# A change to a kernel

A Trainium2 kernel in raw Bass. Each change is traced through the code before it is run; then its result is given, and at the end why.

## The inputs

From the reference program:

~~~python
D_MODEL = 1024
BATCH = 1
SEQ = 512
DEPTH = 1
N_HEADS = 8
N_KV = 2
GQ = N_HEADS // N_KV
HD = 64
Q_WIDTH = N_HEADS * HD
KV_WIDTH = N_KV * HD
WINDOW = 128
BLK = 128
N_FGROUPS = 4
FG_DIM = 128
F_WIDTH = N_FGROUPS * FG_DIM
N_BUCKETS = 32
MAX_DIST = 128
D_FF = 2816
EPS = 1e-6
NEG = -1e30
IN_WIDTH = Q_WIDTH + 2 * KV_WIDTH + F_WIDTH + 2 * D_MODEL
kernel_name = "hybrid_window_gqa_fnet_gated_macaron"
_drawn_inputs = setup_inputs
def setup_inputs(seed: int = 0) -> dict:
    key = jax.random.key(seed)
    ks = jax.random.split(key, 20)
    f32 = jnp.float32
    def w(k, shape, fan_in):
        return jax.random.normal(k, shape, f32) * (fan_in ** -0.5)
    def gain(k, shape):
        return 1.0 + 0.02 * jax.random.normal(k, shape, f32)
    return {
        "x": jax.random.normal(ks[0], (BATCH, SEQ, D_MODEL), f32),
        "g_ffn1": gain(ks[1], (DEPTH, D_MODEL)),
        "w_up1": w(ks[2], (DEPTH, D_MODEL, 2 * D_FF), D_MODEL),
        "w_down1": w(ks[3], (DEPTH, D_FF, D_MODEL), D_FF),
        "g_mix": gain(ks[4], (DEPTH, D_MODEL)),
        "w_in": w(ks[5], (DEPTH, D_MODEL, IN_WIDTH), D_MODEL),
        "b_gate": 0.01 * jax.random.normal(ks[6], (DEPTH, 2 * D_MODEL), f32),
        "sink": 0.5 * jax.random.normal(ks[7], (DEPTH, N_HEADS), f32),
        "rel_bias": 0.5 * jax.random.normal(ks[8], (N_BUCKETS, N_HEADS), f32),
        "w_branch_a": w(ks[9], (DEPTH, Q_WIDTH, D_MODEL), Q_WIDTH),
        "w_branch_b": w(ks[10], (DEPTH, F_WIDTH, D_MODEL), F_WIDTH),
        "w_out": w(ks[11], (DEPTH, D_MODEL, D_MODEL), D_MODEL),
        "g_ffn2": gain(ks[12], (DEPTH, D_MODEL)),
        "w_up2": w(ks[13], (DEPTH, D_MODEL, 2 * D_FF), D_MODEL),
        "w_down2": w(ks[14], (DEPTH, D_FF, D_MODEL), D_FF),
        "g_final": gain(ks[15], (D_MODEL,)),
    }
def setup_inputs(seed=0):
    import zlib
    import numpy as np
    out = dict(_drawn_inputs(seed))
    spreads = {}
    factors = {'g_ffn1': 6.11,
     'g_mix': 7.208,
     'b_gate': 64.0,
     'sink': 8.0,
     'g_ffn2': 7.717,
     'g_final': 8.168}
    for name, (base, spread) in spreads.items():
        noise = np.random.default_rng([zlib.crc32(name.encode()), seed]).standard_normal(out[name].shape)
        drawn = base * np.exp(spread * noise) if base else spread * noise
        out[name] = __import__('jax').numpy.asarray(drawn.astype(out[name].dtype))
    for name, factor in factors.items():
        out[name] = (out[name] * factor).astype(out[name].dtype)
    return out
~~~

## The kernel

This version passes the check below. Parts that the changes do not touch are left out, as marked.

~~~python
from contextlib import ExitStack
import numpy as np
import concourse.bass as bass
from concourse import mybir
F32 = mybir.dt.float32
F32R = mybir.dt.float32r
ACT = mybir.ActivationFunctionType
ALU = mybir.AluOpType
P = 128
SEQ, D_MODEL, D_FF = 512, 1024, 2816
N_HEADS, N_KV, HD = 8, 2, 64
GQ = N_HEADS // N_KV
BLK = WINDOW = 128
N_BUCKETS, MAX_DIST = 32, 128
N_FGROUPS, FG_DIM = 4, 128
Q_WIDTH, KV_WIDTH, F_WIDTH = N_HEADS * HD, N_KV * HD, N_FGROUPS * FG_DIM
EPS, NEG = 1e-6, -1e30
DK = D_MODEL // P
FK = D_FF // P
TB = SEQ // P
# ... lines 21 to 39 left out
G_WIN = [g + 2 * DIRECT for g in G_UP]
G_END = G_DOWN[1] + SLOTS * DK
# ... lines 42 to 51 left out
NORM_FFN1, NORM_MIX, NORM_FFN2, NORM_FINAL = range(4)
B_SUM, B_RSTD = [4, 0, 4, 4], [5, 1, 5]
B_F, B_POS, B_COS, B_SIN, B_VT = [4, 5, 6, 7], [4, 5], 6, 7, 3
B_S = 4
B_PT, B_O = [2, 6], 3
B_B = [0, 1, 7]
HALF = SEQ // 2
# ... lines 59 to 61 left out
HK = DK // 2
# ... lines 63 to 65 left out
NHALF = SEQ // 2
TP = TB // 2
# ... lines 68 to 78 stand in the diff
    rel = np.arange(-WINDOW, WINDOW + 1)
    half = N_BUCKETS // 2
# ... lines 81 to 87 left out
def shape_constants():
    n, k = np.arange(NHALF)[:, None], np.arange(NHALF + 1)[None, :]
    turn = 2 * np.pi * ((n * k) % SEQ) / SEQ
    scale = 1.0 / np.sqrt(SEQ * FG_DIM)
# ... lines 92 to 98 left out
    onehot = np.zeros((N_BUCKETS, NREL + 1), np.float32)
# ... lines 100 to 169 left out
def build(nc, io):
# ... lines 171 to 178 left out
    with ExitStack() as ctx:
# ... lines 180 to 182 left out
        def place(name, shape, dt, offset=None):
            here = at[0] if offset is None else offset
            size = int(np.prod(shape[1:])) * 4
            t = nc.alloc_sbuf_tensor_at(name, shape, dt, offset=here)
            if offset is None:
                at[0] = here + (size + 31) // 32 * 32
            return t, here, (size + 31) // 32 * 32
        cos_t, _, _ = place("cos_t", [P, NHALF + 2], F32)
        consts, _, _ = place("consts", [P, ROWS], F32)
        warm, _, _ = place("warm", [P, 2], F32)
# ... lines 193 to 198 stand in the diff
        sdiff, _, _ = place("sdiff", [P, 2, GQ], F32)
        psumr, _, _ = place("psumr", [P, 2, GQ], F32)
        esink, _, _ = place("esink", [P, 2, GQ], F32)
        den, _, _ = place("den", [P, 2, GQ], F32)
        rden, _, _ = place("rden", [P, 2, GQ], F32)
        at[0] = (at[0] + TILE_AT - 1) // TILE_AT * TILE_AT
        xT, _, _ = place("xT", [P, DK * SEQ], F32)
        h_hi, h_at, _ = place("h_hi", [P, DK * SEQ], F32R)
        h_lo, _, _ = place("h_lo", [P, DK * SEQ], F32R)
        t_sum, _, _ = place("t_sum", [P, 8, HK, HALF], F32, h_at)
        t_lo, _, _ = place("t_lo", [P, 7, HK, HALF], F32R, h_at)
        raw, _, _ = place("raw", [P, SLOTS, DK, P], F32)
        w_hi, _, _ = place("w_hi", [P, SLOTS, DK, P], F32R)
        w_lo, _, _ = place("w_lo", [P, SLOTS, DK, P], F32R)
        rstd, _, _ = place("rstd", [P, SEQ], F32)
        ssum, ssum_at, _ = place("ssum", [P, SEQ], F32)
        sq, _, _ = place("sq", [P, 2, SEQ], F32)
# ... lines 216 to 223 stand in the diff
        assert br_at + SEQ * 4 == ua_at + 3 * SEQ * 4
        gate_t, up_t = [ga_t, gb_t], [ua_t, ub_t]
        s_a, _, _ = place("s_a", [P, GQ, 3 * BLK], F32, ssum_at)
        s_b, _, _ = place("s_b", [P, GQ, 3 * BLK], F32, ua_at)
        s_t = [s_a, s_b]
        uv_t, _, _ = place("uv_t", [P, 3, SEQ], F32, ssum_at)
# ... lines 230 to 236 stand in the diff
        a_t, _, _ = place("a_t", [P, FK * SEQ], F32, al_at)
        hf_at = al_at + (FK - 2 * DK) * SEQ * 4
        assert FK - 2 * DK >= DIRECT
        hf_hi, _, _ = place("hf_hi", [P, DK * SEQ], F32R, hf_at)
        hf_lo, _, _ = place("hf_lo", [P, DK * SEQ], F32R, hf_at + DK * SEQ * 4)
        t_hi, _, t_size = place("t_hi", [P, 7, HK, HALF], F32R, act_at)
        raw_b, _, raw_size = place("raw_b", [P, SLOTS, DK, P], F32, act_at + t_size)
# ... lines 244 to 247 left out
        x_rows, _, xr_size = place("x_rows", [P, TB, D_MODEL], F32, act_at)
        gain_rows, gr_at, gr_size = place("gain_rows", [DK, P], F32, h_at)
        table_b, tb_at, tb_size = place("table_b", [N_BUCKETS, N_HEADS], F32, gr_at + gr_size)
        onehot, _, _ = place("onehot", [N_BUCKETS, NREL + 1], F32, tb_at + tb_size)
# ... lines 252 to 257 left out
        kp_hi, _ = reuse("kp_hi", [P, N_KV, SEQ], F32R)
        kp_lo, _ = reuse("kp_lo", [P, N_KV, SEQ], F32R)
        v_st, _ = reuse("v_st", [P, N_KV, TB, P], F32R)
# ... lines 261 to 263 left out
        qo_hi, _ = reuse("qo_hi", [P, GQ, SEQ], F32R)
        qo_lo, _ = reuse("qo_lo", [P, GQ, SEQ], F32R)
        fy_hi, _ = reuse("fy_hi", [P, N_FGROUPS, SEQ], F32R)
        fy_lo, _ = reuse("fy_lo", [P, N_FGROUPS, SEQ], F32R)
        tab_at = here[0]
        tab_hi, _ = reuse("tab_hi", [P, TABLE], F32R)
        tab_lo, _ = reuse("tab_lo", [P, TABLE], F32R)
        uv_lo, _ = reuse("uv_lo", [P, 2 * TP, SEQ], F32R)
        tab_raw, _, _ = place("tab_raw", [P, TABLE], F32, bias_at)
        pt_hi, pt_at, pt_size = place("pt_hi", [P, 2, GQ * BLK], F32R, uv_at)
        pt_lo, _, _ = place("pt_lo", [P, 2, GQ * BLK], F32R, uv_at + pt_size)
        mix_b, _, _ = place("mix_b", [P, DK * SEQ], F32, tab_at)
        m_hi, _, m_size = place("m_hi", [P, DK * SEQ], F32R, act_at)
        m_lo, _, _ = place("m_lo", [P, DK * SEQ], F32R, act_at + m_size)
        y_rows, _, _ = place("y_rows", [P, TB, D_MODEL], F32, h_at)
        banks = [ctx.enter_context(nc.psum_tensor(f"bank{i}", [P, SEQ], F32)) for i in range(8)]
        def sem(name):
            return ctx.enter_context(nc.semaphore(name))
        x_landed = [sem(f"x_landed{i}") for i in range(4)]
        gain_landed = sem("gain_landed")
        rows_landed, buckets_landed, sink_landed = sem("rows_landed"), sem("buckets_landed"), sem("sink_landed")
# ... lines 285 to 289 left out
        ident_ready, fills_ready = sem("ident_ready"), sem("fills_ready")
        sum_added, rinv_ready = sem("sum_added"), sem("rinv_ready")
        w_hi_ready, h_hi_ready, sq_ready = sem("w_hi_ready"), sem("h_hi_ready"), sem("sq_ready")
        silu_ready, a_hi_ready, gate_ready = sem("silu_ready"), sem("a_hi_ready"), sem("gate_ready")
        proj_hi_ready, tab_hi_ready, exp_ready = sem("proj_hi_ready"), sem("tab_hi_ready"), sem("exp_ready")
        o_shifted, o_added = sem("o_shifted"), sem("o_added")
# ... lines 296 to 306 stand in the diff
        pt_lo_ready, o_lo_ready, eo_lo_ready = sem("pt_lo_ready"), sem("o_lo_ready"), sem("eo_lo_ready")
        uv_formed, uv_lo_ready = sem("uv_formed"), sem("uv_lo_ready")
        y_ready, y_lo_ready = sem("y_ready"), sem("y_lo_ready")
# ... lines 310 to 316 stand in the diff
        f_done, pos_done, ch_done, y_turned = sem("f_done"), sem("pos_done"), sem("ch_done"), sem("y_turned")
        pair_landed = [sem(f"pair_landed{i}") for i in range(2)]
# ... lines 319 to 323 left out
        block = ctx.enter_context(nc.Block())
        ov = out[0].rearrange("(t p) d -> p t d", p=P)
        def tile(t, m):
            if isinstance(m, int):
                return t[:, m * SEQ:(m + 1) * SEQ]
            return t[:, bass.ds(m * SEQ, SEQ)]
        def h_of(n):
            return (h_hi, h_lo) if n == NORM_MIX else (hf_hi, hf_lo)
# ... lines 332 to 334 left out
            return (G_WIN[r] + group) % SLOTS
# ... lines 336 to 342 stand in the diff
            return t[:, slot, N_FGROUPS * kk:N_FGROUPS * (kk + 1), :].rearrange("p f n -> p (f n)")
        def half_rows(v):
            return slice(v * HD, (v + 1) * HD)
# ... lines 346 to 348 left out
        def gain(n, m):
            if isinstance(m, int):
                return consts[:, n * DK + m:n * DK + m + 1]
            return consts[:, bass.ds(m + n * DK, 1)]
        @block.sync
        def _(sp):
            def load(g, dst, src, it=0, n=0):
                if g >= SLOTS or n:
                    sp.wait_ge(w_lo_ready, g - SLOTS + 1 + n * it)
                sp.dma_start(dst, src).then_inc(raw_landed[g % SLOTS], 16)
# ... lines 359 to 373 left out
            def down(r, m, j, n=0):
# ... lines 375 to 379 left out
                else:
                    k0, k1 = DOWN_TILES[j][0], DOWN_TILES[j][2]
                    load(g, raw[:, g % SLOTS, 2:4, :], w_down[r][:, k1:k1 + 2, cols], m, n)
                    cols = slice(m * P, (m + 1) * P) if isinstance(m, int) else bass.ds(sp.snap(m * P), P)
                    sp.dma_start(raw[:, g % SLOTS, 0:2, :], w_down[r][:, k0:k0 + 2, cols]).then_inc(down_second, 16)
            xv = x[0].rearrange("(t p) d -> p t d", p=P)
            for c in range(4):
                w = D_MODEL // 4
                sp.dma_start(x_rows[:, :, c * w:(c + 1) * w], xv[:, :, c * w:(c + 1) * w]).then_inc(x_landed[c], 16)
                if c == 0:
                    up(0, 0, 0)
            for r in range(2):
# ... lines 392 to 404 stand in the diff
                        up(r, it, j, SLOTS)
                if r == 1:
                    sp.wait_ge(w_used, G_UP[1])
                window_loads(r, 0)
                window_loads(r, 1)
                with sp.Fori(0, PAIRS // 2 - 1) as it:
                    window_loads(r, 2, it)
                    window_loads(r, 3, it)
                sp.wait_ge(s4_ready, PAIRS * (r + 1))
# ... lines 414 to 454 left out
            for h in range(2):
                for c in range(2):
                    cols = slice(c * D_MODEL // 2, (c + 1) * D_MODEL // 2)
                    sp.wait_ge(scaled_dve, 2 * h + c + 1)
                    sp.dma_start(ov[:, 2 * h, cols], y_rows[:, 2 * h, cols]).then_inc(out_stored, 16)
            sp.wait_ge(out_stored, 16 * 2 * TB)
        @block.scalar
        def _(act):
            def copy(dst, src, scale=1.0):
                return nc.scalar.activation(dst, src, ACT.Copy, scale=scale)
            def split_hi(g, it=0, n=0):
# ... lines 466 to 480 left out
                    act.wait_ge(w_used, g - SLOTS + 1 + n * it)
# ... lines 482 to 488 stand in the diff
                else:
                    copy(gate_t[odd][:, :], tile(xT, m), scale=gain(n, m)).then_inc(h_hi_ready, 1)
                square(tile(xT, m), odd, first)
# ... lines 492 to 523 stand in the diff
                    act.wait_ge(row_ready, 1)
                    act.dma_start(bias_rows, bias_row[:, :]).then_inc(bias_stored, 16)
                t_rounded(r, T_B11)
                direct_hi(r, 8)
                t_rounded(r, T_1)
                t_rounded(r, T_B21)
                direct_hi(r, 9)
# ... lines 531 to 548 left out
            def group_hi(r, q, group, it=0):
# ... lines 550 to 559 left out
                count = G_WIN[r] + window_count(q, group)
# ... lines 561 to 627 left out
            def ffn_down(r, it, first=False, last=False, n=2 * SLOTS):
                for j in range(2):
# ... lines 630 to 638 left out
                    nrm = NORM_MIX if r == 0 else NORM_FINAL
# ... lines 640 to 644 left out
            for r in range(2):
# ... lines 646 to 651 left out
                if r == 0:
                    act.wait_ge(consts_ready, 1)
# ... lines 654 to 659 left out
                act.dma_start(tab_raw[:, :], io["tables"]).then_inc(tables_landed, 16)
                for step in mixer_schedule(MIXER_SCALAR):
                    kind = step[0]
                    if kind == "f":
                        grp = step[1]
                        if grp == N_FGROUPS - 1:
                            act.wait_ge(rinv_ready, NORM_MIX + 1)
                            for t in range(TP):
                                act.wait_ge(f_done, t + 1)
                                copy(gate_t[t][:, :], banks[B_F[t]][:, :], scale=rinv[:, t:t + 1]).then_inc(f_copied, 1)
                            for nth, i in enumerate((0, 2, 1, 3)):
# ... lines 671 to 676 stand in the diff
                    elif kind == "k":
                        act.wait_ge(out_read, O_K + 1)
                        for v in range(N_KV):
                            for to in range(2):
                                last = copy(kp_hi[half_rows(to), v, :], ga_t[half_rows(v), :])
                        last.then_inc(proj_hi_ready, 1)
                        act.wait_ge(tab_lo_ready, 1)
                        act.wait_ge(bias_stored, 16)
                        diagonals = bass.AP(bias_rows.tensor, 0, [[1, P], [SEQ, N_HEADS], [1, 3 * BLK]])
# ... lines 686 to 688 left out
                    elif kind == "q_round":
                        c = step[1]
                        act.wait_ge(out_read, O_Q + c + 1)
                        for v in range(N_KV):
                            last = copy(q_of[v][half_rows(v), c, :], gate_t[(c + 1) % 2][half_rows(v), :])
                        last.then_inc(proj_hi_ready, 1)
                    elif kind == "turn_v":
                        act.wait_ge(v_turned, 1)
                        v_rows = banks[B_VT][:, :].rearrange("p (t d) -> p t d", t=TB)
                        for v in range(N_KV):
                            last = copy(v_st[:, v, :, half_rows(v)], v_rows[:, :, half_rows(v)])
# ... lines 700 to 717 left out
                    elif kind == "exp":
# ... lines 719 to 721 left out
                        for c in range(GQ):
                            sc = s_t[u % 2][:, c, 0:width]
                            nc.scalar.activation(sc, sc, ACT.Exp, bias=negm[:, u % 2, c:c + 1],
                                                 accum_out=psumr[:, u % 2, c:c + 1])
# ... lines 726 to 753 left out
                def mix(pair, n=SLOTS):
                    for i in range(2):
# ... lines 756 to 759 left out
                        b_gate = consts[:, b + m:b + m + 1] if isinstance(m, int) else consts[:, bass.ds(m + b, 1)]
# ... lines 761 to 793 left out
        def _(dve):
            vec = nc.vector
            def split_lo(g, it=0, n=0):
# ... lines 797 to 799 left out
                vec.tensor_tensor(w_lo[:, s, 0:nk, :], raw[:, s, 0:nk, :], w_hi[:, s, 0:nk, :].bitcast(F32),
                                  ALU.subtract).then_inc(w_lo_ready, 1)
            def lo(dst, full, hi):
                return vec.tensor_tensor(dst, full, hi.bitcast(F32), ALU.subtract)
            def new_h_lo(n, m):
                dve.wait_ge(h_hi_ready, m + (DK * n + 1))
                hi_t, lo_t = h_of(n)
                vec.scalar_tensor_tensor(out=tile(lo_t, m), in0=tile(xT, m), scalar=gain(n, m),
                                         in1=tile(hi_t, m).bitcast(F32), op0=ALU.mult,
                                         op1=ALU.subtract).then_inc(h_lo_ready, 1)
            def norm_factors(n):
                mean(n)
                diagonal(n)
# ... lines 813 to 840 stand in the diff
                    split_lo(m)
            def direct_lo(r, j):
                split_lo(G_UP[r] + j)
            def gate(r, d):
                dve.wait_ge(w_used, G_UP[r] + 2 * d + 1)
                vec.tensor_tensor(gate_t[d % 2][:, :], banks[(O_UP[r] + 2 * d) % BANKS][:, :], rstd[:, :],
                                  ALU.mult).then_inc(out_read, 1)
            def up(r, d):
                dve.wait_ge(w_used, G_UP[r] + 2 * d + 2)
                vec.tensor_tensor(up_t[d % 2][:, :], banks[(O_UP[r] + 2 * d + 1) % BANKS][:, :], rstd[:, :],
                                  ALU.mult).then_inc(out_read, 1)
            def swish(r, d):
                dve.wait_ge(out_read, O_UP[r] + 2 * d + 2)
# ... lines 854 to 881 stand in the diff
                direct_lo(r, 7)
                for i in range(HK, DK):
                    normed_h(nrm, i)
                direct_lo(r, 8)
                gate(r, 2)
                up(r, 2)
                swish(r, 2)
                t_rest(r, T_B11)
                t_rest(r, T_2)
                direct_lo(r, 9)
# ... lines 892 to 1020 left out
            for r in range(2):
# ... lines 1022 to 1032 left out
                for step in mixer_schedule(MIXER_VECTOR):
# ... lines 1034 to 1165 left out
                    elif kind == "take_b":
# ... lines 1167 to 1169 left out
                        bank = banks[B_B[(SLOTS * pair + 2 + i) % 3]]
# ... lines 1171 to 1197 left out
            for h in range(2):
# ... lines 1199 to 1201 left out
                vec.scalar_tensor_tensor(out=xT[:, tail], in0=banks[last_bank(h)][:, cols], scalar=0.5, in1=xT[:, tail],
                                         op0=ALU.mult, op1=ALU.add).then_inc(last_updated, 1)
                dve.wait_ge(last_updated, h + 1)
                vec.tensor_scalar(gate_t[1][:, cols], xT[:, tail], gain(NORM_FINAL, DK - 1), None,
                                  ALU.mult).then_inc(last_scaled, 1)
                mean(NORM_FINAL, (2 * h, 2 * h + 2), h)
                dve.wait_ge(rinv_ready, NORM_FINAL + 1 + h)
                dve.wait_ge(y_rows_ready, DK + h)
                t = 2 * h
                for c in range(2):
                    part = y_rows[:, t, c * D_MODEL // 2:(c + 1) * D_MODEL // 2]
                    vec.tensor_scalar(part, part, rinv[:, t:t + 1], None, ALU.mult).then_inc(scaled_dve, 1)
        @block.gpsimd
        def _(pool):
            nc.gpsimd.memset(ident[:, :], 0.0).then_inc(ident_ready, 1)
# ... lines 1217 to 1231 stand in the diff
                    pool.wait_ge(var_ready, n + 1 + i)
                    nc.gpsimd.tensor_tensor(rinv[:, blocks], var[:, blocks], half[:, blocks],
                                            ALU.pow).then_inc(rinv_ready, 1)
                if n in (NORM_FFN1, NORM_FFN2):
                    r = 0 if n == NORM_FFN1 else 1
                    for i, (to, one, two) in enumerate(((T_1, T_B12, T_B11), (T_2, T_B22, T_1), (T_4, T_B21, T_2),
# ... lines 1238 to 1241 left out
                        nc.gpsimd.tensor_tensor(t_sum[:, to, :, :], t_sum[:, one, :, :], t_sum[:, two, :, :],
                                                ALU.subtract).then_inc(t_formed, 1)
                    for q in range(PAIRS):
# ... lines 1245 to 1248 left out
                        nc.gpsimd.tensor_tensor(s2, a22, s3, ALU.subtract).then_inc(s2_ready, 1)
                        pool.wait_ge(s2_ready, PAIRS * r + q + 1)
                        nc.gpsimd.tensor_tensor(blk[:, pair_slot(r, G3), 0:HK, :], a12, s2,
                                                ALU.subtract).then_inc(s4_ready, 1)
        @block.tensor
        def _(pe):
            def passes(out_ap, pairs, lo_ready=None, first=True, last=True):
                for i, (w, x_) in enumerate(pairs):
                    nc.tensor.matmul(out_ap, w[0], x_[0], start=first and i == 0, stop=False)
                    nc.tensor.matmul(out_ap, w[0], x_[1], start=False, stop=False)
                if lo_ready is not None:
                    pe.wait_ge(*lo_ready)
                for i, (w, x_) in enumerate(pairs):
# ... lines 1262 to 1275 stand in the diff
                    nc.tensor.matmul(out_ap, w_hi[:, s, k, :], xh, start=first and i == 0, stop=False)
                    mm = nc.tensor.matmul(out_ap, w_hi[:, s, k, :], xl, start=False, stop=False)
                    if by_tile:
                        if i == 0:
                            pe.wait_ge(w_lo_ready, g + 1 + n * it)
# ... lines 1281 to 1288 stand in the diff
                                          stop=last and i == len(tiles) - 1)
                if done:
                    mm.then_inc(w_used, 1)
                return mm
# ... lines 1293 to 1296 left out
            def h_ready(n):
                def wait(k):
                    pe.wait_ge(h_hi_ready, DK * n + k + 1)
# ... lines 1300 to 1360 stand in the diff
                pe.wait_ge(w_hi_ready, ready)
# ... lines 1362 to 1364 left out
                for k in range(HK):
                    nc.tensor.matmul(out_ap, w_hi[:, slot, at_ + k, :], hi[:, k, :], start=first and k == 0, stop=False,
                                     skip_group_check=not first)
                    nc.tensor.matmul(out_ap, w_hi[:, slot, at_ + k, :], lo_[:, k, :], start=False, stop=False,
                                     skip_group_check=not first)
                pe.wait_ge(w_lo_ready, ready)
                for k in range(HK):
                    mm = nc.tensor.matmul(out_ap, w_lo[:, slot, at_ + k, :], hi[:, k, :], start=False, stop=k == HK - 1, skip_group_check=not first)
                return mm
            def last_product(r, q, it=0):
                pe.wait_ge(z_read, PAIRS * r + q + 1 + 2 * it)
                product(r, q, it, G3, 0, T_B22, banks[z_bank(r, q % 2)][:, HALF:SEQ], first=False).then_inc(w_used, 1)
# ... lines 1377 to 1399 left out
            def turn_rows(m, odd):
# ... lines 1401 to 1403 left out
                for t in range(TB):
                    mm = nc.tensor.transpose(banks[6 + odd][:, t * P:(t + 1) * P],
# ... lines 1406 to 1428 left out
            for r in range(2):
# ... lines 1430 to 1464 left out
                for step in mixer_schedule(MIXER_TENSOR):
# ... lines 1466 to 1537 left out
                    elif kind == "turn":
# ... lines 1539 to 1546 left out
                        for c in range(GQ):
                            mm = nc.tensor.transpose(banks[B_PT[t % 2]][:, c * BLK:(c + 1) * BLK],
# ... lines 1549 to 1585 left out
                with pe.Fori(0, DK // 2) as pair:
                    pe.wait_ge(pt_lo_ready, turn_index(TB * N_KV, 0))
                    for j in range(SLOTS):
                        if j == 1:
                            pe.wait_ge(o_lo_ready, TB * N_KV)
# ... lines 1591 to 1600 left out
                for j in range(DK):
                    o = O_OUT + j
                    pe.wait_ge(out_read, o - 3)
# ... lines 1604 to 1610 stand in the diff
                    if last_one:
# ... lines 1612 to 1618 stand in the diff
                pe.wait_ge(y_rows_ready, DK - 2 + h)
                for t in (2 * h, 2 * h + 1):
                    mm = nc.tensor.transpose(banks[7][:, t * P:(t + 1) * P], gate_t[1][:, t * P:(t + 1) * P],
                                             ident[:, :])
                mm.then_inc(y_turned, 1)
            pe.wait_ge(out_read, O_DOWN[1] + DK - 2)
            for h in range(2):
                for j in range(SLOTS):
                    def parts(k, tiles=DOWN_TILES[j]):
                        cols = slice(tiles[k] * SEQ + h * HALF, tiles[k] * SEQ + (h + 1) * HALF)
                        return a_hi[:, cols], a_lo[:, cols]
                    mm = granule(G_END - SLOTS + j, banks[last_bank(h)][:, h * HALF:(h + 1) * HALF], parts,
                                 first=j == 0, last=j == SLOTS - 1, done=False)
                    if j == SLOTS - 1:
                        mm.then_inc(last_done, 1)
# ... lines 1634 to 1640 left out
def kernel(**inputs):
# ... lines 1642 to 1644 left out
    arrays, io = {}, {}
    host = {name: np.ascontiguousarray(inputs[name]) for name in INPUTS}
    host.update(shape_constants())
    for name, a in host.items():
        arrays[f"in_{name}_dram"] = a
        io[name] = nc.dram_tensor(f"in_{name}_dram", a.shape, mybir.dt.from_np(a.dtype), kind="ExternalInput").ap()
    io["out"] = nc.dram_tensor("out_dram", (1, SEQ, D_MODEL), F32, kind="ExternalOutput").ap()
# ... lines 1652 to 1654 left out
~~~

## The check

Each version is built for the chip and then run in the instruction-level simulator with its race detector on. The run must end, and the outputs must be finite and agree with the reference within bounds. A version can fail by a data race, a semaphore race, a deadlock, NaN or inf, wrong values, a read of memory that it has not written, or a refusal by the build. The simulator fills memory that was never written with NaN and refuses most reads of bytes that still belong to an earlier tile.

## Change 1, to the kernel above

~~~diff
--- before.py
+++ after.py
@@ -68,11 +68,12 @@
 CH_AT = 2 * TP * NHALF
 TABLE = CH_AT + 2 * FG_DIM
 C_ALL, S_ODD, S_EVEN = slice(P, P + NHALF + 2), slice(0, P), slice(P + NHALF + 1, 2 * NHALF)
-X_BANKS = 6
-X_ORDER = [("h", 0), ("w", 0), ("h", 1), ("h", 2), ("x", 0), ("h", 3), ("h", 4), ("x", 1), ("h", 5),
-           ("h", 6), ("s", 0), ("h", 7), ("x", 2), ("w", 1), ("x", 3), ("x", 4), ("s", 1), ("s", 2),
-           ("s", 3), ("x", 5), ("x", 6), ("x", 7), ("w", 2), ("s", 4), ("s", 5), ("s", 6), ("s", 7),
-           ("w", 3)]
+FILL = [4, 4]
+X_SCALAR = [("h", 0), ("w", 0), ("h", 1), ("c", 0), ("h", 2), ("h", 3), ("h", 4), ("h", 5), ("h", 6), ("h", 7),
+            ("w", 1), ("s", 0), ("s", 1), ("s", 2), ("s", 3), ("w", 2), ("d", 0), ("w", 3)]
+X_VECTOR = [("h", 0), ("x", 0), ("w", 0), ("h", 1), ("h", 2), ("h", 3), ("h", 4), ("h", 5), ("h", 6), ("h", 7),
+            ("x", 6), ("w", 1), ("x", 1), ("x", 2), ("x", 3), ("x", 4), ("x", 5), ("x", 7), ("v", 0), ("w", 2),
+            ("d", 0), ("w", 3)]
 NREL = 2 * WINDOW + 1
 ROWS = 4 * DK + 2 * DK
 def t5_buckets():
@@ -193,6 +194,7 @@
         sink, _, _ = place("sink", [P, N_HEADS], F32)
         half, _, _ = place("half", [P, TB], F32)
         var, _, _ = place("var", [P, TB], F32)
+        row_squares, _, _ = place("row_squares", [P, TB], F32)
         rinv, _, _ = place("rinv", [P, TB], F32)
         mx, _, _ = place("mx", [P, 2, GQ], F32)
         negm, _, _ = place("negm", [P, 2, GQ], F32)
@@ -216,8 +218,10 @@
         p1_t, _, p1_size = place("p1_t", [P, 2, HALF], F32, ssum_at)
         u2_t, _, u2_size = place("u2_t", [P, 2, HALF], F32, ssum_at + p1_size)
         u3_t, _, _ = place("u3_t", [P, HALF], F32, ssum_at + p1_size + u2_size)
-        ga_t, _, _ = place("ga_t", [P, SEQ], F32)
-        gb_t, _, _ = place("gb_t", [P, SEQ], F32)
+        ga_t, ga_at, _ = place("ga_t", [P, SEQ], F32)
+        gb_t, gb_at, _ = place("gb_t", [P, SEQ], F32)
+        diag_hi, _, _ = place("diag_hi", [P, SEQ], F32R, ga_at)
+        diag_lo, _, _ = place("diag_lo", [P, SEQ], F32R, gb_at)
         ua_t, ua_at, _ = place("ua_t", [P, SEQ], F32)
         ub_t, _, _ = place("ub_t", [P, SEQ], F32)
         bias_row, br_at, _ = place("bias_row", [N_HEADS, SEQ], F32)
@@ -230,7 +234,7 @@
         y_t, _, _ = place("y_t", [P, SEQ], F32)
         rows = y_t
         ident, _, _ = place("ident", [P, P], F32)
-        ones, _, _ = place("ones", [P, P], F32)
+        ones_r, _, _ = place("ones_r", [P, P], F32R)
         assert at[0] % (TILE_AT // 2) == 0
         a_hi, act_at, a_size = place("a_hi", [P, FK * SEQ], F32R)
         a_lo, al_at, _ = place("a_lo", [P, FK * SEQ], F32R)
@@ -296,11 +300,13 @@
         pt_hi_ready, o_hi_ready, eo_hi_ready = sem("pt_hi_ready"), sem("o_hi_ready"), sem("eo_hi_ready")
         f_copied, uv_hi_ready, edges_ready = sem("f_copied"), sem("uv_hi_ready"), sem("edges_ready")
         cos_copied, y_hi_ready, m_hi_ready = sem("cos_copied"), sem("y_hi_ready"), sem("m_hi_ready")
+        rows_squared = sem("rows_squared")
         last_squared, y_rows_ready, scaled_act = sem("last_squared"), sem("y_rows_ready"), sem("scaled_act")
         w_lo_ready, h_lo_ready, x_ready = sem("w_lo_ready"), sem("h_lo_ready"), sem("x_ready")
         out_read, product_ready, a_lo_ready = sem("out_read"), sem("product_ready"), sem("a_lo_ready")
         gain_ready, consts_ready, row_ready = sem("gain_ready"), sem("consts_ready"), sem("row_ready")
-        var_ready, diag_ready, rstd_ready = sem("var_ready"), sem("diag_ready"), sem("rstd_ready")
+        var_ready, rstd_ready = sem("var_ready"), sem("rstd_ready")
+        diag_hi_ready, diag_lo_ready = sem("diag_hi_ready"), sem("diag_lo_ready")
         proj_lo_ready, v_lo_ready, tab_lo_ready = sem("proj_lo_ready"), sem("v_lo_ready"), sem("tab_lo_ready")
         v_hi_ready = sem("v_hi_ready")
         s_read, max_ready, den_ready, probs_ready = sem("s_read"), sem("max_ready"), sem("den_ready"), sem("probs_ready")
@@ -310,7 +316,7 @@
         last_updated, last_scaled = sem("last_updated"), sem("last_scaled")
         mixed, m_lo_ready, scaled_dve = sem("mixed"), sem("m_lo_ready"), sem("scaled_dve")
         w_used, turned, bias_done = sem("w_used"), sem("turned"), sem("bias_done")
-        gain_turned, consts_turned = sem("gain_turned"), sem("consts_turned")
+        gain_turned = sem("gain_turned")
         sum_done, rstd_done, v_turned = sem("sum_done"), sem("rstd_done"), sem("v_turned")
         s_done, pt_done, o_done = sem("s_done"), sem("pt_done"), sem("o_done")
         pt_used, last_done = sem("pt_used"), sem("last_done")
@@ -336,7 +342,7 @@
         def halves(ap):
             return ap.rearrange("p (b t) -> p b t", b=2)
         def x_bank(m):
-            return 8 - X_BANKS + m % X_BANKS
+            return [2, 3, 4, 5, 6, 7, 1, 2][m]
         def uv_of(i):
             return uv_t[:, i, :] if i < 3 else ub_t[:, :]
         def group_of_four(t, slot, kk):
@@ -392,13 +398,6 @@
                 if r == 0:
                     for j in range(1, SLOTS):
                         up(0, 0, j)
-                    r0 = 0
-                    for name, nr in (("g_mix", DK), ("g_ffn2", DK), ("g_final", DK), ("b_gate", 2 * DK)):
-                        v = io[name] if name == "g_final" else io[name][0]
-                        sp.dma_start(rows[r0:r0 + nr, 0:P], v.rearrange("(r p) -> r p", p=P)).then_inc(rows_landed, 16)
-                        r0 += nr
-                    sp.dma_start(table_b[:, :], io["rel_bias"]).then_inc(buckets_landed, 16)
-                    sp.dma_start(onehot[:, :], io["onehot"]).then_inc(buckets_landed, 16)
                     sp.dma_start(sink[:, :], io["sink"].broadcast_to([P, N_HEADS])).then_inc(sink_landed, 16)
                 with sp.Fori(1 - r, DIRECT // 2) as it:
                     for j in range(SLOTS):
@@ -482,7 +481,7 @@
                 copy(w_hi[:, s, 0:nk, :], raw[:, s, 0:nk, :]).then_inc(w_hi_ready, 1)
             def square_free(n, m):
                 if not isinstance(m, int) or m >= 3:
-                    act.wait_ge(sum_added, m + ((DK - 1) * n - 2))
+                    act.wait_ge(sum_added, m + ((DK - 1) * (n - 1) - 2))
             def residual(n, m, odd, first=False):
                 if n < NORM_FINAL:
                     copy(tile(h_of(n)[0], m), tile(xT, m), scale=gain(n, m)).then_inc(h_hi_ready, 1)
@@ -492,32 +491,59 @@
             def square(src, odd, first):
                 nc.scalar.activation(ssum[:, :] if first else sq[:, odd, :], src, ACT.Square).then_inc(sq_ready, 1)
             act.dma_start(gain_rows[:, :], io["g_ffn1"][0].rearrange("(r p) -> r p", p=P)).then_inc(gain_landed, 16)
+            r0 = 0
+            for name, nr in (("g_mix", DK), ("g_ffn2", DK), ("g_final", DK), ("b_gate", 2 * DK)):
+                v = io[name] if name == "g_final" else io[name][0]
+                act.dma_start(rows[r0:r0 + nr, 0:P], v.rearrange("(r p) -> r p", p=P)).then_inc(rows_landed, 16)
+                r0 += nr
             act.wait_ge(fills_ready, 1)
-            nc.scalar.activation(warm[:, :], ones[:, 0:2], ACT.Silu)
+            nc.scalar.activation(warm[:, :], ones_r[:, 0:2].bitcast(F32), ACT.Silu)
             act.wait_ge(gain_ready, 1)
+            def diagonal_hi(n):
+                act.wait_ge(rinv_ready, n + 1)
+                for t in range(TB):
+                    last = copy(diag_hi[:, t * P:(t + 1) * P], ident[:, :], scale=rinv[:, t:t + 1])
+                last.then_inc(diag_hi_ready, 1)
             def x_hi(m):
                 act.wait_ge(turned, m + 1)
                 copy(tile(hf_hi, m), banks[x_bank(m)][:, :], scale=gain(NORM_FFN1, m)).then_inc(h_hi_ready, 1)
-            def x_square(m):
-                act.wait_ge(x_ready, m + 1)
-                square_free(NORM_FFN1, m)
-                square(tile(xT, m), m % 2, m == 0)
-            for piece in X_ORDER:
+            def constants():
+                act.wait_ge(bias_done, 1)
+                copy(consts[:, DK:ROWS], banks[1][:, 0:ROWS - DK]).then_inc(consts_ready, 1)
+                act.wait_ge(fills_ready, 3)
+                copy(bias_row[:, P - 1:P - 1 + NREL], banks[1][0:N_HEADS, ROWS:ROWS + NREL]).then_inc(row_ready, 1)
+                act.wait_ge(consts_ready, 1)
+            def x_square(t):
+                if t == 0:
+                    for c in range(4):
+                        act.wait_ge(x_landed[c], 16)
+                else:
+                    act.wait_ge(rows_squared, t)
+                nc.scalar.activation(sq[:, :, :].rearrange("p a b -> p (a b)"), x_rows[:, t, :], ACT.Square,
+                                     accum_out=row_squares[:, t:t + 1]).then_inc(rows_squared, 1)
+            for piece in X_SCALAR:
                 if piece[0] == "h":
                     x_hi(piece[1])
                 elif piece[0] == "s":
                     x_square(piece[1])
+                elif piece[0] == "c":
+                    constants()
                 elif piece[0] == "w":
                     split_hi(piece[1])
+                elif piece[0] == "d":
+                    diagonal_hi(NORM_FFN1)
             def direct_hi(r, j):
                 split_hi(G_UP[r] + j)
             def silu(r, d):
                 act.wait_ge(out_read, O_UP[r] + 2 * d + 1)
                 nc.scalar.activation(gate_t[d % 2][:, :], gate_t[d % 2][:, :], ACT.Silu).then_inc(silu_ready, 1)
             def direct_pairs(r):
-                for j in (4, 5, 6):
-                    direct_hi(r, j)
+                direct_hi(r, 4)
+                direct_hi(r, 5)
+                if r == 1:
+                    diagonal_hi(NORM_FFN2)
                 silu(r, 0)
+                direct_hi(r, 6)
                 silu(r, 1)
                 direct_hi(r, 7)
                 if r == 0:
@@ -671,6 +697,8 @@
                                 act.wait_ge(uv_formed, nth + 1)
                                 copy(uv_hi[:, i, :], uv_of(i)).then_inc(uv_hi_ready, 1)
                         split_hi(G_F + grp + SLOTS)
+                        if grp == 0:
+                            diagonal_hi(NORM_MIX)
                         if grp == 1:
                             act.wait_ge(tables_landed, 16)
                             copy(tab_hi[:, :], tab_raw[:, :]).then_inc(tab_hi_ready, 1)
@@ -813,28 +841,37 @@
                 factors(n)
             def diagonal(n):
                 dve.wait_ge(rinv_ready, n + 1)
+                dve.wait_ge(diag_hi_ready, n + 1)
                 for t in range(TB):
-                    last = vec.tensor_scalar(gb_t[:, t * P:(t + 1) * P], ident[:, :], rinv[:, t:t + 1], None, ALU.mult)
-                last.then_inc(diag_ready, 1)
+                    block = slice(t * P, (t + 1) * P)
+                    last = vec.scalar_tensor_tensor(out=diag_lo[:, block], in0=ident[:, :], scalar=rinv[:, t:t + 1],
+                                                    in1=diag_hi[:, block].bitcast(F32), op0=ALU.mult, op1=ALU.subtract)
+                last.then_inc(diag_lo_ready, 1)
             def factors(n):
                 dve.wait_ge(rstd_done, n + 1)
                 vec.tensor_copy(rstd[:, :], banks[B_RSTD[n]][:, :]).then_inc(rstd_ready, 1)
                 dve.wait_ge(rstd_ready, n + 1)
             def mean(n, blocks=(0, TB), nth=0):
                 t0, t1 = blocks
-                dve.wait_ge(sum_done, n + 1 + nth)
+                dve.wait_ge(sum_done, n + nth)
                 vec.tensor_scalar(var[:, t0:t1], banks[B_SUM[n]][:, 2 * t0:2 * t1:2], 1.0 / D_MODEL, EPS, ALU.mult,
                                   ALU.add).then_inc(var_ready, 1)
             dve.wait_ge(gain_turned, 1)
             vec.tensor_copy(consts[:, 0:DK], banks[0][:, 0:DK]).then_inc(gain_ready, 1)
             dve.wait_ge(gain_ready, 1)
-            for piece in X_ORDER:
+            for piece in X_VECTOR:
                 m = piece[1]
                 if piece[0] == "h":
                     dve.wait_ge(h_hi_ready, m + 1)
                     vec.scalar_tensor_tensor(out=tile(hf_lo, m), in0=banks[x_bank(m)][:, :], scalar=gain(NORM_FFN1, m),
                                              in1=tile(hf_hi, m).bitcast(F32), op0=ALU.mult,
                                              op1=ALU.subtract).then_inc(h_lo_ready, 1)
+                elif piece[0] == "v":
+                    dve.wait_ge(consts_ready, 1)
+                    dve.wait_ge(rows_squared, TB)
+                    vec.tensor_scalar(var[:, :], row_squares[:, :], 1.0 / D_MODEL, EPS, ALU.mult, ALU.add).then_inc(var_ready, 1)
+                elif piece[0] == "d":
+                    diagonal(NORM_FFN1)
                 elif piece[0] == "x":
                     vec.tensor_copy(tile(xT, m), banks[x_bank(m)][:, :]).then_inc(x_ready, 1)
                 elif piece[0] == "w":
@@ -854,28 +891,21 @@
                 dve.wait_ge(silu_ready, DIRECT * r + d + 1)
                 vec.tensor_tensor(tile(a_t, d), gate_t[d % 2][:, :], up_t[d % 2][:, :],
                                   ALU.mult).then_inc(product_ready, 1)
-            def constants():
-                dve.wait_ge(consts_turned, 1)
-                vec.tensor_copy(consts[:, DK:ROWS], banks[6][:, 0:ROWS - DK]).then_inc(consts_ready, 1)
-                dve.wait_ge(fills_ready, 3)
-                dve.wait_ge(bias_done, 1)
-                vec.tensor_copy(bias_row[:, P - 1:P - 1 + NREL], banks[7][0:N_HEADS, 0:NREL]).then_inc(row_ready, 1)
-                dve.wait_ge(consts_ready, 1)
             def direct_pairs(r):
                 nrm = NORM_FFN1 if r == 0 else NORM_FFN2
                 direct_lo(r, 4)
-                mean(nrm)
+                if r == 1:
+                    mean(nrm)
                 direct_lo(r, 5)
-                diagonal(nrm)
-                direct_lo(r, 6)
+                if r == 1:
+                    diagonal(nrm)
                 factors(nrm)
                 gate(r, 0)
                 up(r, 0)
                 gate(r, 1)
+                swish(r, 0)
+                direct_lo(r, 6)
                 up(r, 1)
-                swish(r, 0)
-                if r == 0:
-                    constants()
                 for i in range(HK):
                     normed_h(nrm, i)
                 swish(r, 1)
@@ -1217,15 +1247,17 @@
             pool.wait_ge(ident_ready, 1)
             nc.gpsimd.affine_select(out=ident[:, :], in_=ident[:, :], compare_op=ALU.not_equal, fill=1.0, base=0,
                                     pattern=[[-1, P]], channel_multiplier=1).then_inc(ident_ready, 1)
-            nc.gpsimd.memset(ones[:, :], 1.0).then_inc(fills_ready, 1)
+            nc.gpsimd.memset(ones_r[:, :].bitcast(F32), 1.0).then_inc(fills_ready, 1)
             nc.gpsimd.memset(half[:, :], -0.5).then_inc(fills_ready, 1)
             nc.gpsimd.memset(bias_row[:, :], NEG).then_inc(fills_ready, 1)
             pool.wait_ge(fills_ready, 3)
+            nc.gpsimd.dma_start(table_b[:, :], io["rel_bias"]).then_inc(buckets_landed, 16)
+            nc.gpsimd.dma_start(onehot[:, :], io["onehot"]).then_inc(buckets_landed, 16)
             for n in range(4):
-                for m in range(1, DK - 1 if n == NORM_FINAL else DK):
-                    pool.wait_ge(sq_ready, DK * n + m + 1)
+                for m in () if n == NORM_FFN1 else range(1, DK - 1 if n == NORM_FINAL else DK):
+                    pool.wait_ge(sq_ready, DK * (n - 1) + m + 1)
                     if m > 1:
-                        pool.wait_ge(sum_added, (DK - 1) * n + m - 1)
+                        pool.wait_ge(sum_added, (DK - 1) * (n - 1) + m - 1)
                     nc.gpsimd.tensor_tensor(ssum[:, :], ssum[:, :], sq[:, m % 2, :], ALU.add).then_inc(sum_added, 1)
                 for i in range(2 if n == NORM_FINAL else 1):
                     blocks = slice(2 * i, 2 * i + 2) if n == NORM_FINAL else slice(0, TB)
@@ -1262,14 +1294,11 @@
                     mm = nc.tensor.matmul(out_ap, w[1], x_[0], start=False, stop=last and i == len(pairs) - 1)
                 return mm
             def granule(g, out_ap, x_parts, first=True, last=True, it=0, n=0, tiles=None, x_ready_at=None, done=True,
-                        by_tile=False,
-                        between=None):
+                        by_tile=False):
                 s = g % SLOTS
                 tiles = tiles if tiles is not None else range(granule_tiles(g))
                 pe.wait_ge(w_hi_ready, g + 1 + n * it)
                 for i, k in enumerate(tiles):
-                    if between and by_tile:
-                        between(k)
                     if x_ready_at:
                         x_ready_at(k)
                     xh, xl = x_parts(k)
@@ -1281,8 +1310,6 @@
                         mm = nc.tensor.matmul(out_ap, w_lo[:, s, k, :], xh, start=False,
                                               stop=last and i == len(tiles) - 1)
                 if not by_tile:
-                    if between:
-                        between()
                     pe.wait_ge(w_lo_ready, g + 1 + n * it)
                 for i, k in enumerate(() if by_tile else tiles):
                     mm = nc.tensor.matmul(out_ap, w_lo[:, s, k, :], x_parts(k)[0], start=False,
@@ -1300,61 +1327,60 @@
                     pe.wait_ge(h_lo_ready, DK * n + k + 1)
                 return wait
             def sum_squares(n):
-                pe.wait_ge(sum_added, (DK - 1) * (n + 1))
-                if n == NORM_FFN1:
-                    pe.wait_ge(x_ready, DK)
+                pe.wait_ge(sum_added, (DK - 1) * n)
                 for t in range(TB):
-                    mm = nc.tensor.matmul(banks[B_SUM[n]][:, 2 * t:2 * t + 2], ssum[:, t * P:(t + 1) * P], ones[:, 0:2],
+                    mm = nc.tensor.matmul(banks[B_SUM[n]][:, 2 * t:2 * t + 2], ssum[:, t * P:(t + 1) * P], ones_r[:, 0:2].bitcast(F32),
                                           start=True, stop=True)
                 mm.then_inc(sum_done, 1)
             def spread_factors(n):
-                pe.wait_ge(diag_ready, n + 1)
-                nc.tensor.matmul(banks[B_RSTD[n]][:, :], ones[:, :], gb_t[:, :], start=True, stop=True).then_inc(rstd_done, 1)
+                pe.wait_ge(diag_hi_ready, n + 1)
+                nc.tensor.matmul(banks[B_RSTD[n]][:, :], ones_r[:, :], diag_hi[:, :], start=True, stop=False)
+                pe.wait_ge(diag_lo_ready, n + 1)
+                nc.tensor.matmul(banks[B_RSTD[n]][:, :], ones_r[:, :], diag_lo[:, :], start=False, stop=True).then_inc(rstd_done, 1)
             def x_tile(m):
                 if m % 2 == 0:
                     pe.wait_ge(x_landed[m // 2], 16)
-                if m >= X_BANKS:
-                    pe.wait_ge(x_ready, m - X_BANKS + 1)
+                if m == DK - 2:
+                    pe.wait_ge(row_ready, 1)
+                if m == DK - 1:
+                    pe.wait_ge(x_ready, 1)
                 for t in range(TB):
                     mm = nc.tensor.transpose(banks[x_bank(m)][:, t * P:(t + 1) * P],
                                              x_rows[:, t, m * P:(m + 1) * P], ident[:, :])
                 mm.then_inc(turned, 1)
-            def warm_up(count):
+            def warm_up(count, bank=1):
                 for _ in range(count):
-                    nc.tensor.matmul(banks[1][:, 0:P], ones[:, :], ones[:, :], start=True, stop=True)
+                    nc.tensor.matmul(banks[bank][:, SEQ - P:SEQ], ones_r[:, :].bitcast(F32), ones_r[:, :].bitcast(F32), start=True, stop=True)
             pe.wait_ge(fills_ready, 1)
             warm_up(6)
             pe.wait_ge(ident_ready, 2)
             pe.wait_ge(gain_landed, 16)
             nc.tensor.transpose(banks[0][:, 0:DK], gain_rows[:, :], ident[0:DK, 0:DK]).then_inc(gain_turned, 1)
-            for m in range(X_BANKS):
+            x_tile(0)
+            x_tile(1)
+            warm_up(FILL[0])
+            pe.wait_ge(rows_landed, 16 * 4)
+            nc.tensor.transpose(banks[1][:, 0:ROWS - DK], rows[0:ROWS - DK, 0:P], ident[0:ROWS - DK, 0:ROWS - DK])
+            pe.wait_ge(buckets_landed, 32)
+            nc.tensor.matmul(banks[1][0:N_HEADS, ROWS:ROWS + NREL + 1], table_b[:, :], onehot[:, :], start=True,
+                             stop=True).then_inc(bias_done, 1)
+            warm_up(FILL[1], x_bank(5))
+            for m in range(2, DK):
                 x_tile(m)
-            def other_constants():
-                pe.wait_ge(rows_landed, 16 * 4)
-                nc.tensor.transpose(banks[6][:, 0:ROWS - DK], rows[0:ROWS - DK, 0:P], ident[0:ROWS - DK, 0:ROWS - DK]
-                                    ).then_inc(consts_turned, 1)
-                pe.wait_ge(buckets_landed, 32)
-                nc.tensor.matmul(banks[7][0:N_HEADS, 0:NREL + 1], table_b[:, :], onehot[:, :], start=True,
-                                 stop=True).then_inc(bias_done, 1)
-            def x_rest(k):
-                if k in (2, 4):
-                    x_tile(X_BANKS + k // 2 - 1)
             def ffn_up(r, it, first=False, n=SLOTS):
                 nrm = NORM_FFN1 if r == 0 else NORM_FFN2
                 for j in range(SLOTS):
                     g, o = G_UP[r] + j, O_UP[r] + j
                     if not first or o - 3 > 0:
                         pe.wait_ge(out_read, o - 3 + n * it)
-                    if first and r == 0 and j >= 2:
-                        pe.wait_ge(x_ready, DK)
+                    if first and r == 0 and j >= 1:
+                        pe.wait_ge(x_ready, DK if j > 1 else 2)
                     granule(g, banks[o % BANKS][:, :], hf_parts, it=it, n=n, by_tile=first and j == 0,
-                            x_ready_at=h_ready(nrm) if first and j == 0 else None,
-                            between=x_rest if first and r == j == 0 else
-                            (lambda: spread_factors(nrm)) if first and j == 3 else None)
+                            x_ready_at=h_ready(nrm) if first and j == 0 else None)
+                    if first and r == 1 and j == 1:
+                        sum_squares(nrm)
                     if first and j == 2:
-                        sum_squares(nrm)
-                        if r == 0:
-                            other_constants()
+                        spread_factors(nrm)
             def product(r, q, it, group, at_, t, out_ap, first=True):
                 slot, hi, lo_ = pair_slot(r, group), t_hi[:, t, :, :], t_lo[:, t, :, :]
                 ready = G_WIN[r] + window_count(q, group) + 1 + 2 * SLOTS * it
@@ -1604,7 +1630,7 @@
                     granule(G_OUT + j, banks[o % BANKS][:, :], lambda k: (tile(m_hi, k), tile(m_lo, k)),
                             x_ready_at=mixed_ready if j == 0 else None, by_tile=j == 0)
             def finish(h):
-                pe.wait_ge(sum_added, (DK - 1) * (NORM_FINAL + 1) - 1)
+                pe.wait_ge(sum_added, (DK - 1) * NORM_FINAL - 1)
                 if h:
                     pe.wait_ge(var_ready, NORM_FINAL + 1)
                 for last_one in (False, True):
@@ -1612,7 +1638,7 @@
                         pe.wait_ge(last_squared, h + 1)
                     for t in (2 * h, 2 * h + 1):
                         squares = sq[:, 1, t * P:(t + 1) * P] if last_one else ssum[:, t * P:(t + 1) * P]
-                        mm = nc.tensor.matmul(banks[B_SUM[NORM_FINAL]][:, 2 * t:2 * t + 2], squares, ones[:, 0:2],
+                        mm = nc.tensor.matmul(banks[B_SUM[NORM_FINAL]][:, 2 * t:2 * t + 2], squares, ones_r[:, 0:2].bitcast(F32),
                                               start=not last_one and t == 2 * h, stop=last_one and t == 2 * h + 1)
                 mm.then_inc(sum_done, 1)
                 pe.wait_ge(last_scaled, h + 1)
~~~

### Trace

1. The hunks, in order.
- Schedules: `X_ORDER` splits into `X_SCALAR` and `X_VECTOR`; `FILL` is new.
- Placement: `row_squares` is new; `diag_hi`/`diag_lo` (F32R) alias `ga_t`/`gb_t`; `ones` becomes F32R `ones_r`.
- Semaphores: `rows_squared`, `diag_hi_ready`, `diag_lo_ready` added; `diag_ready`, `consts_turned` removed.
- `x_bank` = [2,3,4,5,6,7,1,2].
- `rows` DMAs move to ACT; `table_b`/`onehot` DMAs move to Pool.
- ACT: `sum_added` counts shift by one norm; `diagonal_hi`, `constants`, row-wise `x_square`; silu order.
- DVE: `diagonal` writes `diag_lo`; `mean` waits `n + nth`; piece "v"; reordered `direct_pairs`.
- Pool: no adds for norm 0.
- PE: bank 1 holds constants and bias; new fills; `spread_factors` at j == 2, `sum_squares` at r == 1, j == 1; `finish` count.

2. Counts. Norm 0 no longer raises `sq_ready`, `sum_added` or `sum_done`. Norm 1 adds reach 7 = (DK-1)·1, norm 2 reach 14, norm 3 has six adds, reaching 20 = 7·3 - 1, which `finish` awaits. Pool waits `sq_ready` 8(n-1)+m+1: norm 1, m=1 gives 2; norm 2, m=7 gives 16. `square_free(1, 3)` waits for 1, the add that read `sq[:, 1]` at m=1. With a register m=0 and n=1 the value is -2; whether that occurs lies in left-out callers. `mean`: norm 1 waits 1, norm 2 waits 2, final waits 3 and 4. `var_ready` still gets its first increment, from "v". All consistent.

3. `ones_r`. Pool writes it as `ones_r[:, :].bitcast(F32)`; `spread_factors` reads it as F32R beside F32R `diag_hi`. 1.0 needs no rounding. Does the build accept an F32-written F32R operand? The Trainium skill does not say; this stays a risk. `diag_lo` uses all-SBUF inputs starting at partition 0, which is legal.

4. Bank 1, first use. Warm-ups write columns 384:512. The transpose writes 0:40 (ROWS - DK = 48 - 8), the bias matmul 48:306 (NREL + 1 = 258) on partitions 0:8. Its `start=True` clears bits only, so columns 0:40 keep their data. `bias_done` rides on the last of them, and the Trainium skill's TensorE page, "Matmul & The Clock Gate", states that matmuls end in program order. ACT reads after `bias_done`. `warm_up(FILL[1], x_bank(5))` goes to bank 7, so PE leaves bank 1 alone until `x_tile(6)`, which waits for `row_ready`, raised by ACT's second and last copy. Shapes match: 257 columns each side.

5. Moved DMAs. `table_b` and `onehot` sit at `h_at`, under `h_hi`; norm 0 writes `hf_hi` instead. They are read at `bias_done`, earlier than before. `rows` = `y_t` is read before `bias_done` too. Both waits (64, 32) equal the full totals.

6. X banks, ACT against DVE. DVE h(m) waits `h_hi_ready` m+1, so ACT is finished with that bank. Bank 2: DVE h0, x0, then `x_tile(7)` waits `x_ready` 1, the x0 copy. ACT h7 follows `turned` 8. DVE order of x copies is 0, 6, 1, 2, 3, 4, 5, 7, so `x_ready` 2 is the x6 copy out of bank 1, and granule j=1 waits for 2. Granules j ≥ 2 wait for 8. This fits output banks 0..3, though `O_UP` and `BANKS` are left out. Granule 0 into bank 0 waits `h_lo_ready`, which DVE raises after `gain_ready`.

7. Deadlock in the opening? ACT "c" needs `bias_done`: PE reaches it after Pool's fills and `ident`, x_tile(0), x_tile(1) and DMAs. ACT w0..w3 need loads. DVE x7 precedes "v"; "v" needs `rows_squared` 4 from ACT s0..s3, whose own waits are `x_landed` and, after s0, `rows_squared`, behind c, h0..h7 and w1 on ACT. Pool then gives `rinv_ready` 1, ACT d0, DVE d0. DVE w2 precedes d0, so granule 2 finishes and `spread_factors(0)` runs. ACT direct_hi(4), (5) need `w_used` 1, 2 (with SLOTS = 4, consistent with j == 3 and `o - 3`). direct_hi(6) needs `w_used` 3. DVE gate(1) needs `w_used` 3, up(1) needs 4. No cycle.

8. Bank 5 for norm 0. `spread_factors(0)` follows granule 2's `x_ready` 8, covering the x3 copy. DVE `factors` reads after `rstd_done`.

9. `x_rows` (at `act_at`, 16 KiB) now has ACT as reader. Later writers of `a_hi`/`t_hi` are on ACT after `rinv_ready`, which descends from `rows_squared` 4. `hf_hi` lies at `al_at` + 12 KiB, apart from it. `raw_b` starts 28 KiB on (7·4·256·4), also apart. The writes to `sq` are chained through `rows_squared`. Is `row_squares` complete when `rows_squared` fires? The increment is on the instruction carrying `accum_out`, so completion covers both outputs.

10. The alias, r=0. `diag_hi`/`diag_lo` are first writers of those bytes. gate(0), gate(1) write `gate_t` after `factors` waits `rstd_done`, so PE has read both diagonals. Ordered.

11. The alias, r=1. Earlier users of `ga_t` are in the mix phase. ACT `diagonal_hi(2)` waits `rinv_ready` 3, which follows all eight squares of norm 2, hence the out projection, hence the mix. The reorder: gate(1), swish(0), direct_lo(6), up(1) keeps `out_read` order gate, up, gate, up. swish(0) waits for out_read +2 and silu. `sum_squares(2)` in bank 4 now runs one granule earlier, after j=1; DVE `mean` sits after direct_lo(4), whose hi needs `w_used` G+1. Granule 2, 3 weights come from left-out code. Bank 4's prior readers are left out.

12. The alias, mixer. `diagonal_hi(NORM_MIX)` at grp 0 writes `ga_t` after `rinv_ready` 2, which descends from the residual squares after FFN1, long after gate use. At grp 3 ACT does `copy(gate_t[t]...)` for t=0,1 after `rinv_ready` 2 and `f_done` t+1. These overwrite `diag_hi` and `diag_lo`. In the passing code t=1 overwrote `gb_t`, read by PE's spread, so `f_done` could order it: the spread precedes `f_done` on PE. The new spread waits `diag_lo_ready` at that same place, so `f_done` 1 also follows DVE's read of `diag_hi`, provided the spread precedes the first `f_done` and not merely the second. With f_done raised in the last group, that is likely; the PE schedule is left out. Deadlock: ACT issues split_hi(G_F + 0 + SLOTS) before the diagonal, needing `w_used` from granule G_F; PE's spread placement relative to it is left out.

13. `consts_ready`: ACT waits on its own increment; DVE waits at "v". `bias_rows` store waits `row_ready`. `bias_row` aliases `s_b` only later.

14. Values. Row squares over 1024 features give `var[p, t]` for token t·128+p, the layout the old sum had. ones·(hi + lo) restores `rinv` along columns.

15. Weighing. No printed line yields a certain fault. The riskiest printed access is x_tile(6) overwriting bank 1, closed by `pe.wait_ge(row_ready, 1)`, and granule 1 by `x_ready` 2. Residual risks, in order: a build refusal over `ones_r`, then a race on the `ga_t` alias in the mixer. The forecast is a pass.

Verdict before the run: it passes the check (chance of passing: 66 in 100).

### Result

The version passed the check.

## Why change 1 passed

A near version failed with a data race:

~~~text
PsumBankConflict: PSUM bank conflict (core 0): Activation READ(bank1) and the earlier PE WRITE(bank1) both use PSUM bank 1, partitions 0-31, and nothing orders them: the earlier instruction is PE instruction #25 and engine Activation is only synchronized with PE instructions through #20.
Prior Instruction I-3721 :  PE Matmult out=[dt.float32@bank1_set+384:[[512, 128], [1, 128]]] in=[dt.float32@ones_r_90_set:[[128, 128], [1, 128]], dt.float32@ones_r_90_set:[[128, 128], [1, 128]]] start_tensor_calc=True stop_tensor_calc=True tile_size=(128, 128) tile_position=(0, 0) 
[cut]
~~~

From that version to this one (the hunks that bear on the fault; one other is left out):

~~~diff
--- before.py
+++ after.py
@@ -509,8 +509,7 @@
                 copy(tile(hf_hi, m), banks[x_bank(m)][:, :], scale=gain(NORM_FFN1, m)).then_inc(h_hi_ready, 1)
             def constants():
-                act.wait_ge(consts_turned, 1)
+                act.wait_ge(bias_done, 1)
                 copy(consts[:, DK:ROWS], banks[1][:, 0:ROWS - DK]).then_inc(consts_ready, 1)
                 act.wait_ge(fills_ready, 3)
-                act.wait_ge(bias_done, 1)
                 copy(bias_row[:, P - 1:P - 1 + NREL], banks[1][0:N_HEADS, ROWS:ROWS + NREL]).then_inc(row_ready, 1)
                 act.wait_ge(consts_ready, 1)
@@ -1350,7 +1349,7 @@
                                              x_rows[:, t, m * P:(m + 1) * P], ident[:, :])
                 mm.then_inc(turned, 1)
-            def warm_up(count):
+            def warm_up(count, bank=1):
                 for _ in range(count):
-                    nc.tensor.matmul(banks[1][:, SEQ - P:SEQ], ones_r[:, :].bitcast(F32), ones_r[:, :].bitcast(F32), start=True, stop=True)
+                    nc.tensor.matmul(banks[bank][:, SEQ - P:SEQ], ones_r[:, :].bitcast(F32), ones_r[:, :].bitcast(F32), start=True, stop=True)
             pe.wait_ge(fills_ready, 1)
             warm_up(6)
@@ -1362,10 +1361,9 @@
             warm_up(FILL[0])
             pe.wait_ge(rows_landed, 16 * 4)
-            nc.tensor.transpose(banks[1][:, 0:ROWS - DK], rows[0:ROWS - DK, 0:P], ident[0:ROWS - DK, 0:ROWS - DK]
-                                ).then_inc(consts_turned, 1)
+            nc.tensor.transpose(banks[1][:, 0:ROWS - DK], rows[0:ROWS - DK, 0:P], ident[0:ROWS - DK, 0:ROWS - DK])
             pe.wait_ge(buckets_landed, 32)
             nc.tensor.matmul(banks[1][0:N_HEADS, ROWS:ROWS + NREL + 1], table_b[:, :], onehot[:, :], start=True,
                              stop=True).then_inc(bias_done, 1)
-            warm_up(FILL[1])
+            warm_up(FILL[1], x_bank(5))
             for m in range(2, DK):
                 x_tile(m)
~~~

The tightest place is PSUM bank 1, which in the opening now holds the warm-up output (columns 384:512), the transposed constants (0:40) and the bias product (48:306). The rule is in the Trainium skill's PSUM page: two engines on one bank and 32-partition quadrant collide even at disjoint columns, so the guard is by bank, not by address.

In the near version, `warm_up(FILL[1])` issued four more matmuls into `banks[1][:, SEQ - P:SEQ]` after the bias matmul, and `constants()` began with `act.wait_ge(consts_turned, 1)`, which covers PE instructions only through the transpose. The message names the writer: I-3721, PE instruction #25, at `bank1_set+384` with `ones_r` operands, against an Activation read synchronized only through #20. Counting from 1, six warm-ups, the gain transpose, eight x transposes and four warm-ups make the constants transpose #20, the bias matmul #21 and the four later warm-ups #22 to #25, so the reader is the `consts` copy.

Two lines keep this version right. `warm_up(FILL[1], x_bank(5))` sends those matmuls to bank 7, whose first ACT reader waits for `turned` 6. `act.wait_ge(bias_done, 1)` now precedes both copies and rides on the last PE write to bank 1 until `x_tile(6)`, which waits `row_ready`. Either edit alone: not run. On a chip such an overlap raises `PSUM_COLLISION` by that page; the simulator pass settles nothing about the chip.

The trace in hindsight. The forecast was right. Step 4 decided it: it named both closing lines, the `bias_done` wait and the bank 7 warm-up. Steps 6 and 7 assumed `O_UP`, `BANKS` and `SLOTS`; step 9 took the writers of `a_hi`/`t_hi` from partly left-out lines; steps 11 and 12 rested on left-out schedules for bank 4 and for the spread before `f_done`. The result settles, for the check, the build's acceptance of `ones_r` as an F32R operand, the `ga_t`/`gb_t` alias in the mixer, and the negative `sum_added` value raised in step 2.

To carry over. When several small results are packed into one PSUM bank, list every PE write to that bank, filler warm-up matmuls included, and check that the reader waits on the last one issued before the bank is handed back; disjoint columns in one quadrant give no protection.
